# A change to a kernel

A Trainium2 kernel in Tile for eight cores. Each change is traced through the code before it is run; then its result is given, and at the end why.

## The inputs

From the reference program:

~~~python
D_MODEL = 1024
BATCH = 1
SEQ = 512
DEPTH = 2
HEAD_DIM = 64
ROPE_DIMS = HEAD_DIM // 4
ROPE_THETA = 500000.0
Q_BLOCK = 128
CONV_W = 3
CONV_WIDTH = 512
DIFF_HEADS = 4
DIFF_V_DIM = 2 * HEAD_DIM
NSA_HEADS = 8
NSA_GROUPS = 2
NSA_HPG = NSA_HEADS // NSA_GROUPS
CMP_BLOCK = 32
CMP_STRIDE = 16
SEL_BLOCK = 64
SEL_TOPK = 16
N_LOCAL_SEL = 2
WINDOW = 512
PHI_HIDDEN = 128
BRANCH_WIDTH = 512
N_BRANCHES = 3
D_FF = 2816
ALPHA = (2 * DEPTH) ** 0.25
BETA = (8 * DEPTH) ** -0.25
LN_EPS = 1e-5
NEG = -1e30
BIG = 1e30
COL_SIZES = (CONV_WIDTH, CONV_WIDTH, CONV_WIDTH,
             DIFF_HEADS * 2 * HEAD_DIM, DIFF_HEADS * 2 * HEAD_DIM, DIFF_HEADS * DIFF_V_DIM,
             NSA_HEADS * HEAD_DIM, 6 * NSA_GROUPS * HEAD_DIM, N_BRANCHES * NSA_HEADS,
             N_BRANCHES * D_MODEL)
D_IN = sum(COL_SIZES)
SPLIT_POINTS = tuple(int(c) for c in np.cumsum(COL_SIZES)[:-1])
kernel_name = 'hybrid_conv_diffattn_nsa_trunk'
_drawn_inputs = setup_float32
def setup_float32(seed: int = 0) -> dict:
    key = jax.random.key(0)
    k = jax.random.split(key, 20)
    def nrm(kk, shape, scale):
        return jax.random.normal(kk, shape, jnp.float32) * scale
    return {
        'x': nrm(k[0], (BATCH, SEQ, D_MODEL), 1.0),
        'w_in': nrm(k[1], (DEPTH, D_MODEL, D_IN), D_MODEL ** -0.5),
        'conv_a_w': nrm(k[2], (DEPTH, CONV_W, CONV_WIDTH), CONV_W ** -0.5),
        'diff_lambda': nrm(k[3], (DEPTH, 4, HEAD_DIM), 0.1),
        'diff_subln': 1.0 + nrm(k[4], (DEPTH, DIFF_V_DIM), 0.02),
        'nsa_cmp_pos': nrm(k[5], (DEPTH, 2, CMP_BLOCK, HEAD_DIM), 0.1),
        'nsa_phi_w1': nrm(k[6], (DEPTH, 2, CMP_BLOCK * HEAD_DIM, PHI_HIDDEN), (CMP_BLOCK * HEAD_DIM) ** -0.5),
        'nsa_phi_w2': nrm(k[7], (DEPTH, 2, PHI_HIDDEN, HEAD_DIM), PHI_HIDDEN ** -0.5),
        'w_branch': nrm(k[8], (DEPTH, N_BRANCHES, BRANCH_WIDTH, D_MODEL), BRANCH_WIDTH ** -0.5),
        'w_o': nrm(k[9], (DEPTH, D_MODEL, D_MODEL), BETA * D_MODEL ** -0.5),
        'ln1_g': 1.0 + nrm(k[10], (DEPTH, D_MODEL), 0.02),
        'ln1_b': nrm(k[11], (DEPTH, D_MODEL), 0.02),
        'ffn_w_up': nrm(k[12], (DEPTH, D_MODEL, 2 * D_FF), D_MODEL ** -0.5),
        'ffn_conv_w': nrm(k[13], (DEPTH, CONV_W, 2 * D_FF), CONV_W ** -0.5),
        'ffn_conv_b': nrm(k[14], (DEPTH, 2 * D_FF), 0.02),
        'ffn_w_down': nrm(k[15], (DEPTH, D_FF, D_MODEL), BETA * D_FF ** -0.5),
        'ln2_g': 1.0 + nrm(k[16], (DEPTH, D_MODEL), 0.02),
        'ln2_b': nrm(k[17], (DEPTH, D_MODEL), 0.02),
    }
def setup_float32(seed=0):
    import zlib
    import numpy as np
    out = dict(_drawn_inputs(seed))
    spreads = {}
    factors = {'diff_lambda': 6.817, 'diff_subln': 8.0, 'nsa_cmp_pos': 8.0, 'ffn_conv_b': 5.922}
    for name, (base, spread) in spreads.items():
        noise = np.random.default_rng([zlib.crc32(name.encode()), seed]).standard_normal(out[name].shape)
        drawn = base * np.exp(spread * noise) if base else spread * noise
        out[name] = __import__('jax').numpy.asarray(drawn.astype(out[name].dtype))
    for name, factor in factors.items():
        out[name] = (out[name] * factor).astype(out[name].dtype)
    return out
def setup_inputs():
    return {k: jnp.asarray(v).astype(jnp.bfloat16) for k, v in setup_float32(0).items()}
~~~

## The kernel

This version passes the check below. Parts that the changes do not touch are left out, as marked.

~~~python
import math
import ml_dtypes
import numpy as np
import concourse.bass as bass
from concourse import mybir
AF = mybir.ActivationFunctionType
ALU = mybir.AluOpType
AX = mybir.AxisListType
BF = mybir.dt.bfloat16
F32 = mybir.dt.float32
S = 512
D = 1024
DEPTH = 2
DFF = 2816
FC = DFF // 8
ALPHA = (2 * DEPTH) ** 0.25
EPS = 1e-5
NEGM = -1e30
NCMP = 31
ZC = 1027
ALL8 = ("core_a", "core_b", "hbm")
DBG = None
def input_shard_spec():
    return {
        "conv_a_w": (None, None, ALL8),
        "w_branch": (None, None, None, ALL8),
        "w_o": (None, None, ALL8),
        "ffn_w_down": (None, ALL8, None),
    }
def _tables():
    ident = np.eye(128, dtype=np.float32)
    q = np.arange(128)[:, None]
    k = np.arange(128)[None, :]
# ... lines 34 to 40 left out
    cmpm = np.where(n * 16 + 31 <= t, 0.0, NEGM).reshape(128, 4 * NCMP)
    common = np.concatenate([ident, cm, sh1, sh2, cr1, cr2, cmpm, np.ones((128, 128))], axis=1)
    per = []
    for p in range(2):
        kk = np.arange(256)[None, :]
        mp = np.where(kk > 2 * q + p, NEGM, 0.0)
        sel = (q == 2 * np.arange(64)[None, :] + p).astype(np.float32)
        per.append(np.concatenate([mp, sel], axis=1))
    half = 8
    pos = np.arange(S, dtype=np.float32)
# ... lines 51 to 56 left out
    f = np.concatenate([C16, S16, cval, np.ones((128, 128))], axis=1).astype(np.float32)
    return (
        common.astype(ml_dtypes.bfloat16),
        np.stack(per).astype(ml_dtypes.bfloat16),
        f,
    )
def kernel(tc, ins, outs):
    nc = tc.nc
    out = outs[0]
    V, A, P, T = nc.vector, nc.scalar, nc.gpsimd, nc.tensor
# ... lines 67 to 76 left out
    NTB, NTP, NTF = tb.shape[1], tp.shape[2], tf.shape[1]
    def dbg(name, ap):
        if DBG is not None:
            DBG(nc, name, ap)
    from contextlib import ExitStack
    with ExitStack() as es:
        cpool = es.enter_context(tc.sbuf_pool(name="const", bufs=1))
# ... lines 84 to 88 left out
        def MM():
            return pmm.tile([128, 512], F32, tag="mm", name="mm")
        TT = MM
        cb = cpool.tile([128, NTB], BF, name="cb")
        xt = one.tile([128, 4, D], BF, tag="xt", name="xt")
# ... lines 94 to 97 left out
        cp = cpool.tile([128, NTP], BF, name="cp")
        cf = cpool.tile([128, NTF], F32, name="cf")
        nc.scalar.dma_start(out=cf[:], in_=tfd[:, :])
        nc.scalar.dma_start(out=cp[:], in_=tpd[bass.ds(pid_a % 2, 1)].rearrange("a p c -> p (a c)"))
        nc.scalar.dma_start(out=cb[:, 128:NTB], in_=tbd[:, 128:NTB])
        ident = cb[:, 0:128]
        cmask = cb[:, 128:256]
        sh1, sh2, cr1, cr2 = (cb[:, 256 + 128 * i : 384 + 128 * i] for i in range(4))
        cmpm = cb[:, 768 : 768 + 4 * NCMP].rearrange("p (b n) -> p b n", b=4)
        ones_b = cb[:, 768 + 4 * NCMP : 768 + 4 * NCMP + 128]
        nhalf = cpool.tile([128, 2], F32, name="nhalf")
        V.memset(nhalf[:], -0.5)
        yR = [xpool.tile([128, 8, 384], BF, name=f"yR{h}") for h in range(2)]
        mR = [xpool.tile([128, 8, 256], BF, name=f"mR{h}") for h in range(2)]
        gR = [[xpool.tile([128, 8, 256], BF, name=f"gR{n}{h}") for h in range(2)] for n in range(2)]
        sR = [[xpool.tile([128, 8, 4], F32, name=f"sR{n}{h}") for h in range(2)] for n in range(2)]
        dR = [xpool.tile([128, 8, 256], BF, name=f"dR{h}") for h in range(2)]
# ... lines 115 to 118 left out
        def seg(l, off, wd):
            return w_in[l][:, bass.ds(off, wd)].rearrange("(k p) c -> p k c", p=128)
        def loads(l, s, which, gated):
            def go(dst, src):
                if gated:
                    z = dst
                    while len(z.shape) > 2:
                        z = z[:, 0]
                    V.memset(z[0:1, 0:1], 0.0)
                nc.sync.dma_start(out=dst, in_=src)
            if "wt" in which:
                s.wt = wpool.tile([128, 8, ZC], BF, tag="wt", name=f"wt{l}")
# ... lines 131 to 145 left out
                ]:
                    go(s.wt[:, :, c : c + wd], seg(l, off, wd))
                    yield
            if "w1" in which:
                s.w1 = wpool.tile([128, 32, 128], BF, tag="w1", name=f"w1_{l}")
                s.w2 = wpool.tile([128, 2, 64], BF, tag="w2", name=f"w2_{l}")
# ... lines 152 to 158 left out
            if "wg" in which:
                s.wg = wpool.tile([128, 8, 384], BF, tag="wg", name=f"wg{l}")
                for b in range(3):
                    go(s.wg[:, :, 128 * b : 128 * b + 128], seg(l, pid * 128 + (4376 + 1024 * b), 128))
                    yield
            if "br" in which:
                wac = wpool.tile([128, 8, 128], BF, tag="wac", name=f"wac{l}")
                wb = wpool.tile([128, 4, 128], BF, tag="wb", name=f"wb{l}")
                wo = wpool.tile([128, 8, 128], BF, tag="wo", name=f"wo{l}")
# ... lines 168 to 176 left out
            if "ffn" in which:
                wu = wpool.tile([128, 8, 768], BF, tag="wu", name=f"wu{l}")
                wd_ = wpool.tile([128, 3, D], BF, tag="wd", name=f"wd{l}")
                s.ffn = wu, wd_
                up = ins["ffn_w_up"][l]
                V.memset(wu[:, :, 384 + FC : 768], 0.0)
# ... lines 183 to 197 left out
        L = [St() for _ in range(DEPTH)]
        for _ in loads(0, L[0], ("wt", "w1", "wg", "br", "ffn"), False):
            pass
        mpar = cp[:, 0:256]
# ... lines 202 to 207 left out
        r1 = one.tile([1, 2 * 192], BF, name="r1")
        P.dma_start(out=r1[:], in_=ins["conv_a_w"].rearrange("l j c -> (l j c)").rearrange("(a f) -> a f", a=1))
        posr = one.tile([32, 2, 2, 64], BF, name="posr")
        P.dma_start(out=posr[:], in_=ins["nsa_cmp_pos"].rearrange("l v j d -> j l v d"))
        lr = one.tile([1, 2, 4, 64], BF, name="lr")
        P.dma_start(out=lr[:], in_=ins["diff_lambda"].rearrange("(a l) v d -> a l v d", a=1))
        rows = one.tile([128, 128], BF, name="rows")
        V.memset(rows[:], 0.0)
        P.dma_start(out=rows[72:74, :], in_=ins["diff_subln"][:, :])
# ... lines 217 to 219 left out
        rows2 = one.tile([8, 2, FC], BF, name="rows2")
# ... lines 221 to 227 left out
        xo = one.tile([128, 4, 128], BF, name="xo")
# ... lines 229 to 231 left out
        gbo = [cpool.tile([2, 2, 128], BF, name=f"gbo{n}") for n in range(2)]
# ... lines 233 to 238 left out
        gbf = cpool.tile([2, D], BF, name="gbf")
        for g in range(2):
            P.dma_start(out=gbf[g : g + 1], in_=lnp[2 + g][1:2, :])
        for k in range(8):
            pt = MM()
            for b in range(4):
                T.matmul(pt[:, 128 * b : 128 * b + 128], xt[:, b, 128 * k : 128 * k + 128], ident, start=True, stop=True)
            V.tensor_copy(gR[1][0][:, k, :], pt[:, 0:256])
            V.tensor_copy(gR[1][1][:, k, :], pt[:, 256:512])
        prm = cpool.tile([128, 128], F32, name="prm")
        fpr = cpool.tile([128, 6, 8], F32, name="fpr")
        gbT = cpool.tile([128, 2, 2, 8, 2], BF, name="gbT")
        caw = cpool.tile([128, 2, 3, 64], BF, name="caw")
        nlam = cpool.tile([128, 2], F32, name="nlam")
        slg = cpool.tile([128, 2], F32, name="slg")
        posT = cpool.tile([128, 2, 32], BF, name="posT")
        diag = [cpool.tile([128, 6, 3, 128], BF, name=f"dg{l}") for l in range(2)]
        def own(ln, gb, l):
            i = 64 + 2 * (2 * ln + gb) + l
            return prm[:, i : i + 1]
        def fconv(l, au, j, t):
            i = 3 * l + j if j < 3 else 6 + l
            return fpr[:, 3 * au + t, i : i + 1]
        nl = one.tile([1, 2], F32, name="nl")
        def params0():
            lp = one.tile([1, 2, 2, 64], F32, name="lp")
            lr4 = lr[:].rearrange("a l (v w) d -> a l v w d", w=2)
            V.tensor_tensor(lp[:], lr4[:, :, :, 0, :], lr4[:, :, :, 1, :], ALU.mult)
            ls = one.tile([1, 2, 2], F32, name="ls")
            V.tensor_reduce(ls[:], lp[:], AX.X, ALU.add)
            A.activation(ls[:], ls[:], AF.Exp)
            V.tensor_tensor(nl[:], ls[:, :, 1], ls[:, :, 0], ALU.subtract)
            for l in range(2):
                li = 0.8 - 0.6 * math.exp(-0.3 * l)
                V.tensor_scalar(nl[:, l : l + 1], nl[:, l : l + 1], -li, None, ALU.add)
        def params1():
            pt = TT()
            T.matmul(pt[:, 0:384], ones_b[0:1, :], r1[:], start=True, stop=True)
            T.matmul(pt[:, 384:386], ones_f[0:1, :], nl[:], start=True, stop=True)
            for l in range(2):
                T.matmul(pt[:, 400 + 32 * l : 432 + 32 * l], posr[:, l].rearrange("j v d -> j (v d)"), ident[0:32, 0:32], start=True, stop=True)
            V.tensor_copy(caw[:], pt[:, 0:384].rearrange("p (l j c) -> p l j c", l=2, j=3))
            V.tensor_copy(nlam[:], pt[:, 384:386])
            V.tensor_copy(posT[:], pt[:, 400:464].rearrange("p (l j) -> p l j", l=2))
        def params2():
            pt = TT()
            T.matmul(pt[:, 0:128], rows[:], ident, start=True, stop=True)
            for au in range(2):
                for t in range(3):
                    n = 128 if t < 2 else 96
                    i = 128 + 8 * (3 * au + t)
                    T.matmul(pt[0:n, i : i + 8], rows2[:, au, 128 * t : 128 * t + n], ident[0:8, 0:8], start=True, stop=True)
            V.memset(fpr[:], 0.0)
            V.tensor_copy(prm[:], pt[:, 0:128])
            for au in range(2):
                V.tensor_copy(fpr[:, 3 * au : 3 * au + 2], pt[:, 128 + 24 * au : 144 + 24 * au].rearrange("p (t i) -> p t i", t=2))
                V.tensor_copy(fpr[0:96, 3 * au + 2], pt[0:96, 144 + 24 * au : 152 + 24 * au])
            for ln in range(2):
                V.tensor_copy(
                    gbT[:, ln].rearrange("p l k g -> p g l k"),
                    prm[:, 32 * ln : 32 * ln + 32].rearrange("p (g l k) -> p g l k", g=2, l=2),
                )
            for l in range(2):
                li = 0.8 - 0.6 * math.exp(-0.3 * l)
                V.tensor_scalar(slg[:, l : l + 1], prm[:, 72 + l : 73 + l], 1.0 - li, None, ALU.mult)
        def make_diag(l):
            for t in range(6):
                for j in range(3):
                    P.tensor_scalar(diag[l][:, t, j, :], ident, fconv(l, t // 3, j, t % 3), None, ALU.mult)
                yield
        def bcast(dst, src, pattern=None, a2a=False):
            sem = cc.sems[semi[0]]
            semi[0] += 1
            if a2a:
                cc.remote_dma_broadcast_einops(dst, src, remote_sem=sem, rearrange="R p S f -> S p R f")
            else:
                cc.remote_dma_broadcast_einops(dst, src, remote_sem=sem, repeat="R p f -> S p R f")
            cc.wait_inc(sem, 16, acquire=[dst])
        class Norm:
            def __init__(self, l, n, h, col=True):
                st = work.tile([128, 4], F32, tag="st", name="st")
                V.tensor_reduce(st[:], sR[n][h][:].rearrange("p r s -> p s r"), AX.X, ALU.add)
                st2 = st[:].rearrange("p (b s) -> p b s", s=2)
                ns = work.tile([128, 2, 2], F32, tag="ns", name="ns", bufs=4)
                V.tensor_scalar(ns[:, :, 0], st2[:, :, 0], -1.0 / D, None, ALU.mult)
                m2 = work.tile([128, 2], F32, tag="m2", name="m2")
                V.tensor_tensor(m2[:], ns[:, :, 0], ns[:, :, 0], ALU.mult)
                ve = work.tile([128, 2], F32, tag="ve", name="ve")
                V.scalar_tensor_tensor(ve[:], st2[:, :, 1], 1.0 / D, m2[:], ALU.mult, ALU.subtract)
                V.tensor_scalar(ve[:], ve[:], EPS, None, ALU.add)
                self.rstd = work.tile([128, 2], F32, tag="rstd", name="rstd", bufs=4)
                P.tensor_tensor(self.rstd[:], ve[:], nhalf[:, 0:2], ALU.pow)
                V.tensor_tensor(ns[:, :, 1], ve[:], self.rstd[:], ALU.mult)
                nsb = work.tile([128, 2, 3], BF, tag="nsb", name="nsb", bufs=4)
                V.tensor_copy(nsb[:, :, 0:2], ns[:])
                V.tensor_copy(nsb[:, :, 2], self.rstd[:])
                pt = TT()
                for b in range(2):
                    T.matmul(pt[0:2, 256 + 128 * b : 384 + 128 * b], nsb[:, b, 0:2], ident, start=True, stop=True)
                if col:
                    for b in range(2):
                        T.matmul(
                            pt[:, 128 * b : 128 * b + 128], nsb[:, b, 2:3].broadcast_to([128, 128]), ident,
                            start=True, stop=True,
                        )
                self.rows = work.tile([2, 256], BF, tag="lnr", name="lnr", bufs=4)
                V.tensor_copy(self.rows[:], pt[0:2, 256:512])
                if col:
                    self.bc = work.tile([128, 256], F32, tag="lbc", name="lbc", bufs=4)
                    A.copy(self.bc[:], pt[:, 0:256])
        def gw(dst, w, ln, l, ncol):
            nt = (ncol + 127) // 128
            nf = ncol // 128
            pt = MM()
            gc = one.tile([128, 9, 2], BF, tag="gc", name="gc")
            for c in range(nt):
                n = min(128, ncol - 128 * c)
                for k in range(8):
                    T.matmul(pt[0:n, 2 * c : 2 * c + 2], w[:, k, 128 * c : 128 * c + n], gbT[:, ln, l, k, :], start=(k == 0), stop=(k == 7))
            V.tensor_copy(gc[:, 0:nf], pt[:, 0 : 2 * nf].rearrange("p (c g) -> p c g", g=2))
            if nt > nf:
                n = ncol - 128 * nf
                V.tensor_copy(gc[0:n, nf], pt[0:n, 2 * nf : 2 * nf + 2])
            for c0 in range(0, nt, 4):
                pt = MM()
                c1 = min(c0 + 4, nt)
                for c in range(c0, c1):
                    n = min(128, ncol - 128 * c)
                    T.matmul(pt[0:2, 128 * (c - c0) : 128 * (c - c0) + n], gc[0:n, c, :], ident[0:n, 0:n], start=True, stop=True)
                m = min(ncol, 128 * c1) - 128 * c0
                V.tensor_copy(dst[:, 128 * c0 : 128 * c0 + m], pt[0:2, 0:m])
        def resid_send(l, n, h, ps, scale, xa_ap):
            r = work.tile([128, 256], BF, tag="r", name="r")
            V.scalar_tensor_tensor(r[:], ps, scale, xa_ap, ALU.mult, ALU.add)
            rg = work.tile([128, 256], BF, tag="rg", name="rg", bufs=4)
            V.tensor_scalar(rg[:], r[:], own(n, 0, l), None, ALU.mult)
            bcast(gR[n][h][:], rg[:])
            sq = work.tile([128, 256], BF, tag="sq", name="sq")
            A.activation(sq[:], r[:], AF.Square)
            pt = TT()
            for b in range(2):
                T.matmul(pt[:, 2 * b : 2 * b + 1], r[:, 128 * b : 128 * b + 128], ones_b[:, 0:1], start=True, stop=True)
                T.matmul(pt[:, 2 * b + 1 : 2 * b + 2], sq[:, 128 * b : 128 * b + 128], ones_b[:, 0:1], start=True, stop=True)
            ss = work.tile([128, 4], F32, tag="ss4", name="ss4", bufs=4)
            V.tensor_copy(ss[:], pt[:, 0:4])
            bcast(sR[n][h][:], ss[:])
            return rg
        evi = [0]
        def evac(dst, src, sc=None):
            evi[0] += 1
            if evi[0] % 2:
                if sc is None:
                    V.tensor_copy(dst, src)
                else:
                    V.tensor_scalar(dst, src, sc, None, ALU.mult)
            else:
                A.activation(dst, src, AF.Copy, scale=1.0 if sc is None else sc)
        def layer_tiles(l):
            s = L[l]
            s.zq = one.tile([128, 4, 640], BF, tag="zq", name="zq")
            s.vsw = one.tile([128, 4, 2, 65], BF, tag="vsw", name="vsw")
            s.vd = one.tile([128, 4, 129], BF, tag="vd", name="vd")
            s.zc = one.tile([128, 4, 195], BF, tag="zc", name="zc")
            P.memset(s.vsw[:, :, :, 64:65], 1.0)
            P.memset(s.vd[:, :, 128:129], 1.0)
            s.kdT = one.tile([128, 512], BF, tag="kdT", name="kdT")
            s.qdT = one.tile([128, 256], BF, tag="qdT", name="qdT")
            s.kswT = one.tile([128, 512], BF, tag="kswT", name="kswT")
            s.nqT = one.tile([128, 512], BF, tag="nqT", name="nqT")
            s.kcvT = one.tile([128, 512], BF, tag="kcvT", name="kcvT")
            s.yt = one.tile([128, 4, 128], BF, tag="yt", name="yt")
            s.up = one.tile([128, 4, 3, 64], BF, tag="up", name="up")
            s.ng = one.tile([128, 4, 3], F32, tag="ng", name="ng")
            s.tg = one.tile([128, 3, 512], BF, tag="tg", name="tg")
            s.oc = one.tile([128, 4, 64], F32, tag="oc", name="oc")
            s.hb = one.tile([128, 2], F32, tag="hb", name="hb")
            s.hg = one.tile([128, 2, NCMP], BF, tag="hg", name="hg")
            s.kcc = one.tile([64, NCMP], BF, tag="kcc", name="kcc")
            s.xa = work.tile([128, 512], BF, tag="xa", name="xa")
            s.nin = [None, None]
            s.nmid = [None, None]
            s.rg1 = [None, None]
            s.rg2 = [None, None]
        def ffn_tiles(l):
            s = L[l]
            s.hbuf = one.tile([128, 6, 514], BF, tag="xt", name="hbuf")
            P.memset(s.hbuf[:, :, 0:2], 0.0)
            s.xb = work.tile([128, 512], BF, tag="xa", name="xb")
            s.gbu = one.tile([2, 768], BF, tag="gbu", name="gbu")
            gw(s.gbu, s.ffn[0], 0, l, 768)
        def fold_in(l):
            s = L[l]
            s.gbz = one.tile([2, ZC], BF, name="gbz")
            gw(s.gbz, s.wt, 1, l - 1, ZC)
            s.gbg = one.tile([2, 384], BF, name="gbg")
            gw(s.gbg, s.wg, 1, l - 1, 384)
        ZCH = ((0, 384), (384, 704), (704, 1027))
        def Z(l, h):
            s = L[l]
            xh = gR[1][h]
            zq, vsw, vd, zc = s.zq, s.vsw, s.vd, s.zc
            def open_(b, c):
                c0, c1 = ZCH[c]
                pt = MM()
                for k in range(8):
                    T.matmul(pt[:, 0 : c1 - c0], xh[:, k, 128 * b : 128 * b + 128], s.wt[:, k, c0:c1], start=(k == 0), stop=(k == 7 and l == 0))
                return pt
            def close(pt, b, c):
                c0, c1 = ZCH[c]
                B = 2 * h + b
                sc = None
                if l > 0:
                    T.matmul(pt[:, 0 : c1 - c0], s.nin[h].rows[:, 128 * b : 128 * b + 128], s.gbz[:, c0:c1], start=False, stop=True)
                    sc = s.nin[h].rstd[:, b : b + 1]
                if c == 0:
                    evac(zq[:, B, 64:448], pt[:, 0:384], sc)
                elif c == 1:
                    evac(zq[:, B, 448:640], pt[:, 0:192], sc)
                    evac(vsw[:, B, :, 0:64], pt[:, 192:320].rearrange("p (w d) -> p w d", w=2), sc)
                else:
                    evac(vd[:, B, 0:128], pt[:, 0:128], sc)
                    evac(zc[:, B, :], pt[:, 128:323], sc)
            pts = []
            for c in range(2):
                for b in range(2):
                    pts.append((open_(b, c), b, c))
                    if l == 0:
                        close(*pts.pop())
                    if (b, c) != (1, 1):
                        yield
            if l > 0:
                s.nin[h] = Norm(l - 1, 1, h)
            for p in pts:
# ... lines 472 to 476 left out
            ta = work.tile([128, 2, 8, 16], F32, tag="ropa", name="ropa")
            tb2 = work.tile([128, 2, 8, 16], F32, tag="ropb", name="ropb")
# ... lines 479 to 488 left out
            for pair in (((s.kcvT, 512), (s.nqT, 0)), ((s.kswT, 384), (s.kdT, 128))):
                pt = MM()
                for i, (dst, lo) in enumerate(pair):
                    for b in range(2):
                        c = 256 * i + 128 * b
                        T.matmul(pt[:, c : c + 128], zq[:, 2 * h + b, lo : lo + 128], ident, start=True, stop=True)
                V.tensor_copy(pair[0][0][:, hs], pt[:, 0:256])
                A.copy(pair[1][0][:, hs], pt[:, 256:512])
# ... lines 497 to 501 left out
        def XA(l, h):
            s = L[l]
            hs = slice(256 * h, 256 * h + 256)
            pt = MM()
            if l == 0:
                for b in range(2):
                    T.matmul(pt[:, 128 * b : 128 * b + 128], xo[:, 2 * h + b, :], ident, start=True, stop=True)
                A.activation(s.xa[:, hs], pt[:, 0:256], AF.Copy, scale=ALPHA)
            else:
                T.matmul(pt[:, 0:256], ident, L[l - 1].rg2[h][:], start=True, stop=False)
                T.matmul(pt[:, 0:256], gbo[1][:, l - 1, :], s.nin[h].rows[:], start=False, stop=True)
                V.scalar_tensor_tensor(s.xa[:, hs], pt[:, 0:256], ALPHA, s.nin[h].bc[:], ALU.mult, ALU.mult)
        def CONV(l, h):
            s = L[l]
            zc, up = s.zc, s.up
            uu = work.tile([128, 2, 64], BF, tag="uu", name="uu")
            V.tensor_tensor(uu[:], zc[:, 2 * h : 2 * h + 2, 64:128], zc[:, 2 * h : 2 * h + 2, 128:192], ALU.mult)
            for b in range(2):
                V.tensor_tensor(
                    up[:, 2 * h + b], uu[:, b].unsqueeze(1).broadcast_to([128, 3, 64]), caw[:, l], ALU.mult
                )
            pt = MM()
            for b in range(2):
                B = 2 * h + b
                po = pt[:, 64 * b : 64 * b + 64]
                T.matmul(po, ident, up[:, B, 2, :], start=True, stop=False)
                T.matmul(po, sh1, up[:, B, 1, :], start=False, stop=False)
                if B > 0:
                    T.matmul(po, cr1, up[:, B - 1, 1, :], start=False, stop=False)
                    T.matmul(po, cr2, up[:, B - 1, 0, :], start=False, stop=False)
                T.matmul(po, sh2, up[:, B, 0, :], start=False, stop=True)
            V.tensor_tensor(
                s.yt[:, 2 * h : 2 * h + 2, 0:64],
                pt[:, 0:128].rearrange("p (b c) -> p b c", b=2),
                zc[:, 2 * h : 2 * h + 2, 0:64],
                ALU.mult,
            )
            ngh = s.ng[:, 2 * h : 2 * h + 2]
            A.activation(ngh, zc[:, 2 * h : 2 * h + 2, 192:195], AF.Tanh, scale=0.5)
            V.tensor_scalar(ngh, ngh, 0.5, 0.5, ALU.mult, ALU.add)
        def CMP(l, h):
            s = L[l]
            n0, n1 = (0, 15) if h == 0 else (15, NCMP)
            nn = n1 - n0
            B0 = 2 * h
            ph = [TT(), TT()]
            for j in range(32):
                for kv in range(2):
                    sl = slice(64 * kv, 64 * kv + 64)
                    T.matmul(ph[kv][:, 0:nn], s.w1[sl, j, :], s.kcvT[sl, j + 16 * n0 : j + 16 * (n1 - 1) + 1 : 16], start=(j == 0), stop=(j == 31))
            if h == 0:
                for kv in range(2):
                    sl = slice(64 * kv, 64 * kv + 64)
                    for j in range(32):
                        T.matmul(ph[kv][:, 32:33], s.w1[sl, j, :], posT[sl, l, j : j + 1], start=(j == 0), stop=(j == 31))
                for kv in range(2):
                    V.tensor_copy(s.hb[:, kv : kv + 1], ph[kv][:, 32:33])
            for kv in range(2):
                A.activation(s.hg[:, kv, n0:n1], ph[kv][:, 0:nn], AF.Gelu, bias=s.hb[:, kv : kv + 1])
            yield
            vcc = work.tile([NCMP, 65], BF, tag="vcc", name="vcc")
            P.memset(vcc[:, 64:65], 1.0)
            pt = TT()
            T.matmul(pt[0:64, 0:nn], s.w2[:, 0, :], s.hg[:, 0, n0:n1], start=True, stop=True)
            T.matmul(pt[0:n1, 64:128], s.hg[:, 1, 0:n1], s.w2[:, 1, :], start=True, stop=True)
            V.tensor_copy(s.kcc[:, n0:n1], pt[0:64, 0:nn])
            V.tensor_copy(vcc[0:n1, 0:64], pt[0:n1, 64:128])
            yield
            pt = TT()
            p4 = pt[:, 0 : 2 * n1].rearrange("p (b n) -> p b n", b=2)
            for b in range(2):
                B = B0 + b
                T.matmul(p4[:, b, :], s.nqT[0:64, 128 * B : 128 * B + 128], s.kcc[:, 0:n1], start=True, stop=False)
                T.matmul(p4[:, b, :], ident, cmpm[:, B, 0:n1], start=False, stop=True)
            mx = work.tile([128, 2], F32, tag="cmx", name="cmx")
            V.tensor_reduce(mx[:], p4, AX.X, ALU.max)
            sc_ = work.tile([128, 2, NCMP], F32, tag="csc", name="csc")
            V.tensor_tensor(sc_[:, :, 0:n1], p4, mx[:].unsqueeze(2).broadcast_to([128, 2, n1]), ALU.subtract)
            pc = work.tile([128, 2, NCMP], BF, tag="cpc", name="cpc")
            A.activation(pc[:, :, 0:n1], sc_[:, :, 0:n1], AF.Exp, scale=0.125)
            yield
            pt = TT()
            for b in range(2):
                T.matmul(pt[0:n1, 128 * b : 128 * b + 128], pc[:, b, 0:n1], ident, start=True, stop=True)
            pcT = work.tile([NCMP, 256], BF, tag="pcT", name="pcT")
            A.copy(pcT[0:n1], pt[0:n1, 0:256])
            yield
            pt = TT()
            po4 = pt[:, 0:130].rearrange("p (b n) -> p b n", b=2)
            for b in range(2):
                T.matmul(po4[:, b, :], pcT[0:n1, 128 * b : 128 * b + 128], vcc[0:n1], start=True, stop=True)
            rc = work.tile([128, 2], F32, tag="crc", name="crc")
            V.reciprocal(rc[:], po4[:, :, 64])
            V.tensor_tensor(rc[:], rc[:], cval[:, B0 : B0 + 2], ALU.mult)
            V.tensor_tensor(rc[:], rc[:], s.ng[:, B0 : B0 + 2, 0], ALU.mult)
            V.tensor_tensor(s.oc[:, B0 : B0 + 2], po4[:, :, 0:64], rc[:].unsqueeze(2).broadcast_to([128, 2, 64]), ALU.mult)
            yield
        def ATT(l, h):
            s = L[l]
            ys = work.tile([128, 384], BF, tag="ys", name="ys")
            units = [(0, 2 * h), (0, 2 * h + 1), (1, 0)]
            def par_(u):
                kind, B = u
                if kind == 0:
                    return s.nqT, slice(128 * B, 128 * B + 128), s.kswT, B + 1
                return s.qdT, slice(128 * h, 128 * h + 128), s.kdT, 2 * (h + 1)
            def S_(u):
                qT, qs, kT, nkb = par_(u)
                nk = 128 * nkb
                s2 = [MM(), MM()]
                for w in range(2):
                    sl = slice(64 * w, 64 * w + 64)
                    T.matmul(s2[w][:, 0:nk], qT[sl, qs], kT[sl, 0:nk], start=True, stop=True)
                mk, mn = (cmask, 128) if u[0] == 0 else (mpar, 256)
                for w in range(2):
                    T.matmul(s2[w][:, nk - mn : nk], ident, mk, start=False, stop=True, skip_group_check=True)
                nm = work.tile([128, 2], BF, tag="nm", name="nm", bufs=3)
                for w in range(2):
                    V.tensor_reduce(nm[:, w : w + 1], s2[w][:, 0:nk], AX.X, ALU.max, negate=True)
                return nm
            def ST_(u, nm):
                qT, qs, kT, nkb = par_(u)
                nk = 128 * nkb
                mk, nmb = (cmask, 1) if u[0] == 0 else (mpar, 2)
                st = [MM(), MM()]
                for w in range(2):
                    T.matmul(
                        st[w][:, 0:nk], nm[:, w : w + 1].broadcast_to([128, 128]),
                        ident.unsqueeze(1).broadcast_to([128, nkb, 128]), start=True, stop=True,
                    )
                    for j in range(nmb):
                        c = nk - 128 * nmb + 128 * j
                        T.matmul(st[w][:, c : c + 128], mk[:, 128 * j : 128 * j + 128], ident, start=False, stop=True, skip_group_check=True)
                for j in range(nkb):
                    for w in range(2):
# ... lines 637 to 641 left out
                pT = work.tile([128, 2, 512], BF, tag="pT", name="pT")
                for w in range(2):
                    A.activation(pT[:, w, 0:nk], st[w][:, 0:nk], AF.Exp, scale=0.125)
                return pT
            def AV_(u, pT):
                _, _, _, nkb = par_(u)
                dv = 65 if u[0] == 0 else 129
                po = TT()
                for w in range(2):
                    for j in range(nkb):
                        T.matmul(
                            po[:, dv * w : dv * w + dv], pT[:, w, 128 * j : 128 * j + 128],
                            s.vsw[:, j, w, :] if u[0] == 0 else s.vd[:, j, :], start=(j == 0), stop=(j == nkb - 1),
                        )
                po2 = po[:, 0 : 2 * dv].rearrange("p (w d) -> p w d", w=2)
                cs = work.tile([128, 2], F32, tag="cs", name="cs")
                V.reciprocal(cs[:], po2[:, :, dv - 1])
                if u[0] == 0:
                    B = u[1]
                    V.tensor_tensor(cs[:], cs[:], s.ng[:, B, 1:3], ALU.mult)
                    t1 = work.tile([128, 64], F32, tag="t1", name="t1")
                    V.scalar_tensor_tensor(t1[:], po2[:, 0, 0:64], cs[:, 0:1], s.oc[:, B, :], ALU.mult, ALU.add)
                    V.scalar_tensor_tensor(s.yt[:, B, 64:128], po2[:, 1, 0:64], cs[:, 1:2], t1[:], ALU.mult, ALU.add)
                    return None
                V.tensor_scalar(cs[:, 1:2], cs[:, 1:2], nlam[:, l : l + 1], None, ALU.mult)
                t1 = work.tile([128, 128], F32, tag="t1d", name="t1d")
                V.tensor_scalar(t1[:], po2[:, 1, 0:128], cs[:, 1:2], None, ALU.mult)
                od = work.tile([128, 128], F32, tag="od", name="od")
                V.scalar_tensor_tensor(od[:], po2[:, 0, 0:128], cs[:, 0:1], t1[:], ALU.mult, ALU.add)
                sq = work.tile([128, 128], F32, tag="sqd", name="sqd")
                ssd = work.tile([128, 1], F32, tag="ssd", name="ssd")
# ... lines 673 to 675 left out
                ob = work.tile([128, 128], BF, tag="ob", name="ob")
                V.tensor_scalar(ob[:], od[:], ssd[:], None, ALU.mult)
                return ob
            def OUT(u, ob):
                pt = TT()
                if u[0] == 0:
                    b = u[1] - 2 * h
                    T.matmul(pt[:, 0:128], s.yt[:, u[1], :], ident, start=True, stop=True)
                    evac(ys[:, 128 * b : 128 * b + 128], pt[:, 0:128])
                else:
                    T.matmul(pt[:, 0:128], ob[:], ident, start=True, stop=True)
                    V.tensor_scalar(ys[:, 256:384], pt[:, 0:128], slg[:, l : l + 1], None, ALU.mult)
            ud, u0, u1 = units[2], units[0], units[1]
# ... lines 689 to 708 left out
        def G(l, h):
            s = L[l]
            xh = gR[1][h]
            gs = slice(256 * h, 256 * h + 256)
            for g0, ng in ((0, 2), (2, 1)):
                pt = MM()
                for g in range(ng):
                    for k in range(8):
                        T.matmul(
                            pt[:, 256 * g : 256 * g + 256], s.wg[:, k, 128 * (g0 + g) : 128 * (g0 + g) + 128], xh[:, k, :],
                            start=(k == 0 and g == 0), stop=(k == 7 and l == 0), skip_group_check=True,
                        )
                    if l > 0:
                        T.matmul(
                            pt[:, 256 * g : 256 * g + 256], s.gbg[:, 128 * (g0 + g) : 128 * (g0 + g) + 128], s.nin[h].rows[:],
                            start=False, stop=True, skip_group_check=True,
                        )
                    if g + 1 < ng:
                        yield
                p2 = pt[:, 0 : 256 * ng].rearrange("p (g f) -> p g f", g=ng)
                tt = s.tg[:, g0 : g0 + ng, gs]
                if l > 0:
                    V.tensor_tensor(tt, p2, s.nin[h].bc[:].unsqueeze(1).broadcast_to([128, ng, 256]), ALU.mult)
                    A.activation(tt, tt, AF.Tanh, scale=0.5)
                else:
                    A.activation(tt, p2, AF.Tanh, scale=0.5)
                yield
        def BR(l, h):
            s = L[l]
            wac, wb, wo = s.br
            y = yR[h]
            gs = slice(256 * h, 256 * h + 256)
            pab, pcx = MM(), MM()
            pa, pb = pab[:, 0:256], pab[:, 256:512]
            for r in range(8):
                T.matmul(pa, wac[0:64, r, :], y[0:64, r, 0:256], start=(r == 0), stop=(r == 7))
                T.matmul(pcx[:, 0:256], wac[64:128, r, :], y[64:128, r, 0:256], start=(r == 0), stop=(r == 7))
            for hh in range(4):
                T.matmul(
                    pb.rearrange("p (i q) -> p i q", q=2), wb[:, hh, :],
                    y[:, 2 * hh : 2 * hh + 2, 256:384].rearrange("p q i -> p i q"), start=False, stop=(hh == 3), skip_group_check=True,
                )
            ms = []
            for g, pp in ((0, pa), (2, pcx), (1, pb)):
                m = work.tile([128, 256], BF, tag=f"m{g}", name=f"m{g}")
                V.scalar_tensor_tensor(m[:], s.tg[:, g, gs], 1.0, pp[:, 0:256], ALU.add, ALU.mult)
                ms.append(m)
                if g == 2:
                    V.tensor_tensor(ms[0][:], ms[0][:], ms[1][:], ALU.add)
            mo = work.tile([128, 256], BF, tag="mo", name="mo")
            V.tensor_tensor(mo[:], ms[0][:], ms[2][:], ALU.add)
            bcast(mR[h][:], mo[:])
            dbg(f"mo{l}{h}", mo[:])
        def WO(l, h):
            s = L[l]
            pt = MM()
            for r in range(8):
                T.matmul(pt[:, 0:256], s.br[2][:, r, :], mR[h][:, r, :], start=(r == 0), stop=(r == 7))
            s.rg1[h] = resid_send(l, 0, h, pt[:, 0:256], 0.5, s.xa[:, 256 * h : 256 * h + 256])
            dbg(f"rg1{l}{h}", s.rg1[h][:])
        def FFN(l, h):
            s = L[l]
            wu, wd = s.ffn
            hbuf = s.hbuf
            hs = slice(256 * h, 256 * h + 256)
            xh = gR[0][h]
            ff = work.tile([128, 3, 256], BF, tag="ff", name="ff")
            ga = work.tile([128, 3, 256], BF, tag="ga", name="ga")
            def uo(t):
                pt = MM()
                for q in range(2):
                    for k in range(8):
                        c = 384 * q + 128 * t
                        T.matmul(
                            pt[:, 256 * q : 256 * q + 256], wu[:, k, c : c + 128], xh[:, k, :],
                            start=(k == 0 and q == 0), stop=False, skip_group_check=True,
                        )
                return pt
            def uc(pt, t):
                nrm = s.nmid[h]
                for q in range(2):
                    c = 384 * q + 128 * t
                    T.matmul(pt[:, 256 * q : 256 * q + 256], s.gbu[:, c : c + 128], nrm.rows[:], start=False, stop=True, skip_group_check=True)
                V.tensor_tensor(
                    hbuf[:, t : t + 4 : 3, 2 + 256 * h : 258 + 256 * h], pt[:].rearrange("p (q f) -> p q f", q=2),
                    nrm.bc[:].unsqueeze(1).broadcast_to([128, 2, 256]), ALU.mult,
                )
            def cv(t):
                pt = MM()
                for q in range(2):
                    for j in range(3):
                        T.matmul(
                            pt[:, 256 * q : 256 * q + 256], diag[l][:, 3 * q + t, j, :], hbuf[:, 3 * q + t, 256 * h + j : 256 * h + j + 256],
                            start=(j == 0), stop=(j == 2),
                        )
                A.activation(ga[:, t, :], pt[:, 0:256], AF.Gelu, bias=fconv(l, 0, 3, t))
                V.scalar_tensor_tensor(ff[:, t, :], pt[:, 256:512], fconv(l, 1, 3, t), ga[:, t, :], ALU.add, ALU.mult)
            p = []
            for t in range(3):
                p.append(uo(t))
                if t < 2:
                    yield
# ... lines 811 to 814 left out
            pt = TT()
            T.matmul(pt[:, 0:256], ident, s.rg1[h][:], start=True, stop=False)
            T.matmul(pt[:, 0:256], gbo[0][:, l, :], s.nmid[h].rows[:], start=False, stop=True)
            V.scalar_tensor_tensor(s.xb[:, hs], pt[:, 0:256], ALPHA, s.nmid[h].bc[:], ALU.mult, ALU.mult)
# ... lines 819 to 821 left out
            ds = work.tile([128, 8, 256], BF, tag="ds", name="ds")
            pts = []
            def dn(i, t):
                kt = 128 if t < 2 else 96
                for q in range(2):
                    c = 128 * (2 * i + q)
                    T.matmul(
                        pts[i][:, 256 * q : 256 * q + 256], wd[0:kt, t, c : c + 128], ff[0:kt, t, :],
                        start=(t == 0 and q == 0), stop=(t == 2), skip_group_check=True,
                    )
            for i in range(4):
                pts.append(MM())
                dn(i, 0)
                dn(i, 1)
# ... lines 836 to 844 left out
            yield
        def RED(l, h):
            s = L[l]
            pt = MM()
            for r in range(8):
                T.matmul(pt[:, 0:256], ident, dR[h][:, r, :], start=(r == 0), stop=(r == 7))
            s.rg2[h] = resid_send(l, 1, h, pt[:, 0:256], 1.0, s.xb[:, 256 * h : 256 * h + 256])
            dbg(f"rg2{l}{h}", s.rg2[h][:])
        def FIN(h):
            xh = gR[1][h]
            pts = []
            def fo(b, c):
                pt = MM()
                for k in range(4):
                    T.matmul(
                        pt[:, 128 * k : 128 * k + 128], xh[:, 4 * c + k, 128 * b : 128 * b + 128], ident,
                        start=(k == 0), stop=True, skip_group_check=True,
                    )
                return pt
            def fc(pt, b, c, ob, nrm):
                T.matmul(pt[:], nrm.rows[:, 128 * b : 128 * b + 128], gbf[:, 512 * c : 512 * c + 512], start=False, stop=True, skip_group_check=True)
                if c:
                    V.tensor_scalar(ob[:, 512:1024], pt[:], nrm.rstd[:, b : b + 1], None, ALU.mult)
                else:
                    A.activation(ob[:, 0:512], pt[:], AF.Copy, scale=nrm.rstd[:, b : b + 1])
            p0, p1 = fo(0, 0), fo(0, 1)
            nrm = Norm(DEPTH - 1, 1, h, col=False)
            for b in range(2):
                ob = work.tile([128, D], BF, tag="fin", name="fin")
                if b:
                    p0, p1 = fo(1, 0), fo(1, 1)
                fc(p0, b, 0, ob, nrm)
                fc(p1, b, 1, ob, nrm)
                B = 2 * h + b
                (nc.sync if b == 0 else nc.scalar).dma_start(out=out[0, 128 * B : 128 * B + 128, :], in_=ob[:])
        from itertools import chain
        def once(f):
            f()
            yield
        def seq(*parts):
            return chain.from_iterable(once(p) if callable(p) else p for p in parts)
        def drain(*parts):
            for _ in seq(*parts):
                pass
        def weave(dense, sparse, n=1):
            for _ in dense:
                for _ in range(n):
                    next(sparse, None)
        def both(dense, other, n=1):
            for _ in dense:
                for _ in range(n):
                    next(other, None)
                yield
        def at(dense, events):
            todo = list(events)
            for i, _ in enumerate(dense):
                for e in [e for e in todo if e[0] == i + 1]:
                    todo.remove(e)
                    e[1]()
                yield
            for e in todo:
                e[1]()
        M = mybir.EngineType
        es.enter_context(tc.manual_schedule(engines={M.PE, M.Activation, M.DVE, M.Pool}))
        def sparse(l, h):
            return seq(lambda: CONV(l, h), CMP(l, h), ATT(l, h))
        for l in range(DEPTH):
            last = l + 1 == DEPTH
            layer_tiles(l)
            sa, sb = sparse(l, 0), sparse(l, 1)
            if l == 0:
                params0()
                drain(at(Z(0, 0), [(4, params1)]))
                XA(0, 0)
                zb = at(Z(0, 1), [(1, params2), (4, lambda: XA(0, 1))])
                next(zb)
                next(zb)
                weave(zb, sa)
                drain(make_diag(0))
                weave(G(0, 0), sa)
                drain(sa)
                ffn_tiles(0)
            else:
                drain(at(both(Z(l, 0), pf), [(6, lambda: RED(l - 1, 1))]))
                XA(l, 0)
                weave(both(G(l, 0), pf), sa)
                weave(Z(l, 1), sa)
                drain(sa)
                XA(l, 1)
                ffn_tiles(l)
            pf = iter(()) if last else loads(l + 1, L[l + 1], ("wt", "w1", "wg", "br"), True)
            weave(both(G(l, 1), pf), sb)
            BR(l, 0)
            for _ in range(4):
                next(sb)
            WO(l, 0)
            for _ in range(3):
                next(sb)
            dg = iter(()) if last else make_diag(1)
            weave(at(both(FFN(l, 0), pf, 2), [(4, lambda: BR(l, 1)), (7, lambda: WO(l, 1))]), seq(sb, dg))
            ev = [(3, lambda: RED(l, 0))]
            if not last:
                ev.append((6, lambda: fold_in(l + 1)))
            weave(at(both(FFN(l, 1), pf, 2), ev), dg)
            drain(pf)
            if not last:
                pf = loads(l + 1, L[l + 1], ("ffn",), True)
        FIN(0)
        RED(DEPTH - 1, 1)
        FIN(1)
~~~

## The check

Each version is built for the chip and then run in the instruction-level simulator with its race detector on. The run must end, and the outputs must be finite and agree with the reference within bounds. A version can fail by a data race, a semaphore race, a deadlock, NaN or inf, wrong values, a read of memory that it has not written, or a refusal by the build. The simulator fills memory that was never written with NaN and refuses most reads of bytes that still belong to an earlier tile. Tile gives a tile its slot at its first write; tiles of one tag take their slots in the order in which the code first writes them, while other ready work may be reordered; a deadlock over slots is found when the kernel is built. The race detector takes semaphore waits and drains, with what follows from them, as order. Queue order serves between TensorE's matmuls and transposes, except in the row-tile case below; on another engine it does not order a compute instruction's write after an earlier compute instruction's read, whatever the distance. It also counts as data races, when nothing orders them, two engines on one PSUM bank and 32-partition quadrant, reads included; two matmuls from different row tiles of one tiling mode into one bank and quadrant; and two Pool instructions in which different Q7 cores both read or both write the same 16 partitions, the cores being counted from each operand's start partition. A wait on an engine's compute instruction covers its earlier compute instructions. Most reads of SBUF or PSUM bytes last written under another tensor's name are refused, padding included.

## Change 1, to the kernel above

~~~diff
--- before.py
+++ after.py
@@ -304,7 +304,10 @@
         def make_diag(l):
             for t in range(6):
                 for j in range(3):
-                    P.tensor_scalar(diag[l][:, t, j, :], ident, fconv(l, t // 3, j, t % 3), None, ALU.mult)
+                    if j == 1:
+                        V.tensor_scalar(diag[l][:, t, j, :], ident, fconv(l, t // 3, j, t % 3), None, ALU.mult)
+                    else:
+                        A.activation(diag[l][:, t, j, :], ident, AF.Copy, scale=fconv(l, t // 3, j, t % 3))
                 yield
         def bcast(dst, src, pattern=None, a2a=False):
             sem = cc.sems[semi[0]]
@@ -359,6 +362,7 @@
             if nt > nf:
                 n = ncol - 128 * nf
                 V.tensor_copy(gc[0:n, nf], pt[0:n, 2 * nf : 2 * nf + 2])
+            yield
             for c0 in range(0, nt, 4):
                 pt = MM()
                 c1 = min(c0 + 4, nt)
@@ -367,6 +371,7 @@
                     T.matmul(pt[0:2, 128 * (c - c0) : 128 * (c - c0) + n], gc[0:n, c, :], ident[0:n, 0:n], start=True, stop=True)
                 m = min(ncol, 128 * c1) - 128 * c0
                 V.tensor_copy(dst[:, 128 * c0 : 128 * c0 + m], pt[0:2, 0:m])
+            yield
         def resid_send(l, n, h, ps, scale, xa_ap):
             r = work.tile([128, 256], BF, tag="r", name="r")
             V.scalar_tensor_tensor(r[:], ps, scale, xa_ap, ALU.mult, ALU.add)
@@ -425,13 +430,13 @@
             P.memset(s.hbuf[:, :, 0:2], 0.0)
             s.xb = work.tile([128, 512], BF, tag="xa", name="xb")
             s.gbu = one.tile([2, 768], BF, tag="gbu", name="gbu")
-            gw(s.gbu, s.ffn[0], 0, l, 768)
+            return gw(s.gbu, s.ffn[0], 0, l, 768)
         def fold_in(l):
             s = L[l]
             s.gbz = one.tile([2, ZC], BF, name="gbz")
-            gw(s.gbz, s.wt, 1, l - 1, ZC)
             s.gbg = one.tile([2, 384], BF, name="gbg")
-            gw(s.gbg, s.wg, 1, l - 1, 384)
+            yield from gw(s.gbz, s.wt, 1, l - 1, ZC)
+            yield from gw(s.gbg, s.wg, 1, l - 1, 384)
         ZCH = ((0, 384), (384, 704), (704, 1027))
         def Z(l, h):
             s = L[l]
@@ -907,7 +912,15 @@
         M = mybir.EngineType
         es.enter_context(tc.manual_schedule(engines={M.PE, M.Activation, M.DVE, M.Pool}))
         def sparse(l, h):
-            return seq(lambda: CONV(l, h), CMP(l, h), ATT(l, h))
+            c, a = CMP(l, h), ATT(l, h)
+            CONV(l, h)
+            yield
+            for step in (c, a), (c, a), (c,), (c, a), (c,), (a,), (a,), (a,):
+                for g in step:
+                    next(g, None)
+                yield
+        pf = iter(())
+        fold = iter(())
         for l in range(DEPTH):
             last = l + 1 == DEPTH
             layer_tiles(l)
@@ -919,33 +932,33 @@
                 zb = at(Z(0, 1), [(1, params2), (4, lambda: XA(0, 1))])
                 next(zb)
                 next(zb)
-                weave(zb, sa)
-                drain(make_diag(0))
-                weave(G(0, 0), sa)
-                drain(sa)
-                ffn_tiles(0)
+                dg = make_diag(0)
+                weave(both(zb, dg), sa)
+                fg = seq(dg, ffn_tiles(0))
+                weave(both(G(0, 0), fg), sa)
+                drain(sa, fg)
             else:
-                drain(at(both(Z(l, 0), pf), [(6, lambda: RED(l - 1, 1))]))
+                drain(at(both(Z(l, 0), pf), [(1, lambda: drain(fold)), (6, lambda: RED(l - 1, 1))]))
                 XA(l, 0)
                 weave(both(G(l, 0), pf), sa)
-                weave(Z(l, 1), sa)
+                drain(pf)
+                fg = ffn_tiles(l)
+                weave(both(Z(l, 1), fg), sa)
                 drain(sa)
                 XA(l, 1)
-                ffn_tiles(l)
             pf = iter(()) if last else loads(l + 1, L[l + 1], ("wt", "w1", "wg", "br"), True)
             weave(both(G(l, 1), pf), sb)
             BR(l, 0)
-            for _ in range(4):
+            for _ in range(3):
                 next(sb)
             WO(l, 0)
-            for _ in range(3):
+            for _ in range(2):
                 next(sb)
             dg = iter(()) if last else make_diag(1)
-            weave(at(both(FFN(l, 0), pf, 2), [(4, lambda: BR(l, 1)), (7, lambda: WO(l, 1))]), seq(sb, dg))
-            ev = [(3, lambda: RED(l, 0))]
-            if not last:
-                ev.append((6, lambda: fold_in(l + 1)))
-            weave(at(both(FFN(l, 1), pf, 2), ev), dg)
+            weave(at(both(FFN(l, 0), pf, 2), [(4, lambda: BR(l, 1)), (7, lambda: WO(l, 1))]), sb)
+            drain(sb)
+            fold = iter(()) if last else seq(dg, fold_in(l + 1))
+            weave(at(both(FFN(l, 1), pf, 2), [(3, lambda: RED(l, 0))]), fold, 1)
             drain(pf)
             if not last:
                 pf = loads(l + 1, L[l + 1], ("ffn",), True)
~~~

### Trace

1. The diff in order.
 - `make_diag`: Pool `tensor_scalar` becomes V for j=1 and A `activation` Copy for j=0,2. Touches `diag[l]`, `fpr`, `ident`.
 - `gw`: becomes a generator with a yield after `gc` is filled and one at the end. Touches `gc`, tag "mm", `dst`.
 - `ffn_tiles`: still a plain function, returns the `gw` generator. Touches `hbuf` (tag "xt"), `xb`, `gbu`.
 - `fold_in`: becomes a generator over `gbz`, `gbg`.
 - `sparse`: a generator that interleaves CMP (c) and ATT (a).
 - `pf`, `fold`: initialised before the layer loop.
 - l=0 branch: `dg` woven into Z(0,1), `ffn_tiles(0)` moved before G(0,0), `fg` woven into G.
 - l=1 branch: `drain(fold)` at event 1, `drain(pf)` before `ffn_tiles(l)`, `fg` woven into Z(1,1).
 - tail: `next(sb)` counts 4,3 become 3,2; `dg` and `fold_in` go into FFN(l,1).

2. Are the `make_diag` operands legal? The A form is `A.activation(diag..., ident, AF.Copy, scale=fconv(...))`: SBUF bf16 input, bf16 output and a [128,1] F32 scale, the kind of scale `evac` uses with `rstd`. The ScalarE page of the Trainium skill says the scale may be a per-partition pointer operand. The V form has one tensor input plus a scalar, all starting at partition 0. `V.memset(fpr[:], 0.0)` precedes the copies, so rows 96 to 127 of t=2 are zero, not unwritten. Closed.

3. Are those bytes ordered? V and A write disjoint j slices of `diag[l]`; PE reads them in `cv`. Tile derives the waits from the accesses. `fpr` comes from `params2`, event (1, ...) of `zb`; `next(zb)` runs twice before `dg` advances, so the event has fired.

4. Does `gw` still run? Every caller must iterate. l=0: `fg = seq(dg, ffn_tiles(0))`; the call runs eagerly, the returned generator is not callable, so `seq` chains it, and `drain(sa, fg)` exhausts it. l=1: 768 columns give nt=6, nf=6. The first `next` fills `gc`, the second runs c0=0 and c0=4 and writes all of `gbu`. Z has three yields in its open loop alone, so two `next` calls are certain before FFN(1,0). `fold_in` uses `yield from`. No lost body.

5. Can two `gw` bodies hold the single "gc" tile at once? A second `gw` filling `gc` before the first one's transposes could deadlock the slot. Orders: gbu(0) ends at `drain(sa, fg)`; gbz then gbg run serially in `fold`; `drain(fold)` at event 1 of Z(1,0) ends them; gbu(1) begins at Z(1,1). Never two.

6. Are the weights there? `fold` spends six `next` calls on `make_diag(1)`, so `fold_in(1)` starts at step 7 of FFN(0,1) or later; formerly event 6. `pf` advances two per step as before, so `L[1].wt` and `wg` exist no later relative to `fold_in`, and `drain(pf)` precedes the late `drain(fold)`. For l=1, `s.ffn[0]` is evaluated in `ffn_tiles(1)`, after `pf` has run `s.ffn = wu, wd_`.

7. Are `gbz` and `gbg` ready? Z(1,0) opens tile one, yields, and event 1 drains `fold`. `close`, reading `s.gbz`, comes after all four opens and the Norm. `gbg` is read first in G(1,0). `diag[1]`, read in FFN(1,0), is complete by the same drain.

8. `hbuf` earlier, tag "xt". At l=0, `P.memset(s.hbuf[:, :, 0:2], 0.0)` takes `xt`'s slot; `xt`'s printed readers are the start-up transposes. At l=1 it precedes Z(1,1), but the last `hbuf(0)` readers are in FFN(0,1), already issued. `xb` gets its slot only at its first write in FFN, so the "xa" first writes stay xa(0), xb(0), xa(1), xb(1).

9. Could "mm" run out? The pool's count is on a left-out line. In Z(1,1) three tiles are open at the third yield; `gw` opens one at a time and closes it before yielding; S_ and ST_ open two and evacuate inside the function. In Z(1,0) event 1 has one tile open while `fold` opens one at a time. A question is whether slots rotate: tile one would then be met again after many short tiles. Slots come from those that are free, so only simultaneous holders count. FFN(0,1) carries up to four `pts` tiles plus one for `gw`; RED, at event 3, uses two. That is at most five open at once in FFN(0,1).

10. `sparse` by hand. CMP has five yields; c is advanced at steps 1 to 5, so its last body, writing `s.oc`, runs at step 5. ATT gets steps 1, 2, 4, 6, 7, 8: six advances. AV_ for kind 0 reads `s.oc[:, B, :]`, so it must not lie in the first three. The ATT body's ordering lines are left out; `ud, u0, u1 = units[2], units[0], units[1]` puts the diff unit, which needs no `oc`, first. The old schedule gave ATT at most seven advances before BR(l,1) at event 4, having used 1 for CONV and 5 for CMP out of 13. Six is consistent but not proven, and nothing printed contradicts it.

11. `next(sb)` exhaustion: G yields three times, then 3, then 2, making 8 of 9 yields. No StopIteration. FFN step 1 takes the ninth, which is ATT's sixth advance, so all six precede BR(l,1) at event 4; `drain(sb)` ends it before layer 1's `layer_tiles` memsets `vsw` and `vd`.

12. Inputs of the earlier ATT steps: `sa` starts after Z(l,0) is drained, so `kdT`, `kswT`, `nqT`, `vd` columns for h=0 exist; `nlam` and `slg` come from `params1` and `params2`, both earlier; `s.ng` comes from CONV, which still runs first. CMP and ATT share no printed work tag, only "mm".

13. Broadcasts: each `bcast` takes its own index from `semi`, the code is the same on every core, and the number of broadcasts is unchanged. Overwrites of `yR`, `mR` and `gR` by the next layer still follow data that every core must first send: RED(0,h) needs every core's dR, which follows its G(0,h) through `tg` and BR. No waited broadcast is issued after its reader.

14. Weighing. No printed line shows a fault. The riskiest new access is AV_'s read of `s.oc` under the interleaving; step 5 of `sparse`, with c's fifth advance, closes it if the kind-0 AV_ is at the fourth ATT advance or later. Second is a lost ATT tail if it yields more than six times. Both rest on left-out lines; the forecast is a pass.

Verdict before the run: it passes the check (chance of passing: 80 in 100).

### Result

The version passed the check.

## Why change 1 passed

A near version read memory that it had not written, or went out of bounds:

~~~text
concourse.bass_interp.WorkerFailure: Worker process crashed during simulation: 1 (exit code 1), 2 (exit code 1), 3 (exit code 1), 5 (exit code 1), 7 (exit code 1), 8 (exit code 1)
Worker 1 raised RuntimeError: Attempt to read data for sbuf tensor dg0_285 (id: 50) accessed memory that's uninitialized
(The other workers' errors are in this exception's `raised`, and on stderr.)
~~~

From that version to this one:

~~~diff
--- before.py
+++ after.py
@@ -933,6 +933,7 @@
                 next(zb)
                 next(zb)
-                weave(both(zb, make_diag(0)), sa)
-                fg = ffn_tiles(0)
+                dg = make_diag(0)
+                weave(both(zb, dg), sa)
+                fg = seq(dg, ffn_tiles(0))
                 weave(both(G(0, 0), fg), sa)
                 drain(sa, fg)
~~~

The easiest place to break is a generator that nobody runs to its end. `make_diag(0)` writes one `t` of `diag[0]` per step and needs six steps, while `both(zb, dg)` gives it only one per remaining yield of `zb`, after two `next(zb)` calls have already gone by. The number of those yields lies partly in left-out lines of `Z`.

Here the generator keeps a name: `dg = make_diag(0)`, then `fg = seq(dg, ffn_tiles(0))`, and `drain(sa, fg)` runs whatever is left, so all of `diag[0]` is written before `cv` reads it in FFN(0,0).

In the near version `make_diag(0)` was passed anonymously to `both`, and `fg` held only `ffn_tiles(0)`. When `zb` ended, the generator was dropped with some `t` unwritten. Its message, a read of `dg0_285` that is "uninitialized", fits: `dg0` is `diag[0]`. The reader is likely `cv`'s matmul, the only printed one. That `zb` had fewer than six steps left after the two `next(zb)` calls follows from that run. The rule, that a started generator must have been run past its writes before what they write is read, comes from the code; the refusal of unwritten bytes comes from the message.

On a chip. No chip run of this version is shown, and a pass in the simulator leaves that open.

The trace in hindsight. The forecast was right. Step 4 decides it: `seq` chains the generators and `drain(sa, fg)` exhausts them. It argues this for `gw` and closes with "No lost body"; the same chain finishes `dg`. The trace checks completion explicitly for `diag[1]` in step 7 but for `diag[0]` only through that chain, and it does not count how far `zb` alone would carry `make_diag(0)`. Recounted: six diagonal steps, nine `sparse` yields, eight used before FFN, six ATT advances, thirteen old advances. Step 9 rested on an unseen pool size and step 10 on left-out ATT lines; the pass settles both for the simulator.

To carry over. When work is moved into a generator that is woven beside another, check that it is run past its writes before the first read of what it writes, by a count of its steps or by a later drain that still holds that generator by name.
